# A change to a kernel

A Trainium2 kernel in raw Bass. Each change is traced through the code before it is run; then its result is given, and at the end why.

## The inputs

From the reference program:

~~~python
D_MODEL = 1024
BATCH = 1
SEQ = 128
DEPTH = 2
DEC_BATCH = 1
DEC_SEQ = 512
PAST_LEN = 128
GRID_W = 64
POOL_WINDOWS = (2, 4, 8, 16)
POOL_GROUPS = 4
POOL_GC = 128
POOL_WIDTH = POOL_GROUPS * POOL_GC
NA_HEADS = 8
NA_HEAD_DIM = 64
NA_WIDTH = NA_HEADS * NA_HEAD_DIM
NA_WIN_ROWS = 8
NA_WIN_COLS = 16
MLA_HEADS = 8
MLA_NOPE_DIM = 64
MLA_ROPE_DIM = 32
MLA_V_DIM = 64
MLA_QK_DIM = MLA_NOPE_DIM + MLA_ROPE_DIM
MLA_Q_LORA = 384
MLA_KV_LORA = 256
MLA_WIDTH = MLA_HEADS * MLA_V_DIM
N_BRANCHES = 3
BRANCH_WIDTH = 512
IN_SPLIT_SIZES = (POOL_WIDTH, NA_WIDTH, NA_WIDTH, NA_WIDTH, MLA_Q_LORA, MLA_KV_LORA, MLA_ROPE_DIM, N_BRANCHES * D_MODEL)
IN_COLS = POOL_WIDTH + 3 * NA_WIDTH + MLA_Q_LORA + MLA_KV_LORA + MLA_ROPE_DIM + N_BRANCHES * D_MODEL
N_GROUPS = 4
EXPERTS_PER_GROUP = 4
N_EXPERTS = N_GROUPS * EXPERTS_PER_GROUP
TOP_K = 2
EXPERT_FF = 256
ROPE_BASE = 10000.0
EPS = 1e-6
Q_BLOCK = 128
NEG_INF = -1e30
kernel_name = 'hybrid_diffusion_prefix_step'
~~~

The reference program's inputs, by name, type and shape:

~~~text
x_prompt: float32 [1, 128, 1024]
x_sample: float32 [1, 512, 1024]
cache_na_k: float32 [1, 2, 128, 8, 64]
cache_na_v: float32 [1, 2, 128, 8, 64]
cache_mla_ckv: float32 [1, 2, 128, 256]
cache_mla_kpe: float32 [1, 2, 128, 32]
c: float32 [1, 1024]
c_ctx: float32 [1024]
w_mod: float32 [2, 1024, 6144]
b_mod: float32 [2, 6144]
g_pre_mix: float32 [2, 1024]
g_post_mix: float32 [2, 1024]
g_pre_ffn: float32 [2, 1024]
g_post_ffn: float32 [2, 1024]
w_in: float32 [2, 1024, 5792]
w_pool: float32 [2, 4, 128, 128]
pool_scale: float32 [2, 512]
na_rpb: float32 [2, 8, 15, 31]
mla_q_norm: float32 [2, 384]
mla_w_uq: float32 [2, 384, 768]
mla_kv_norm: float32 [2, 256]
mla_w_ukv: float32 [2, 256, 1024]
w_branch: float32 [2, 3, 512, 1024]
w_out: float32 [2, 1024, 1024]
w_group_router: float32 [2, 1024, 4]
w_expert_router: float32 [2, 1024, 16]
w_exp_gate: float32 [2, 16, 1024, 256]
w_exp_up: float32 [2, 16, 1024, 256]
w_exp_down: float32 [2, 16, 256, 1024]
~~~

## The kernel

This version passes the check below. Parts that the changes do not touch are left out, as marked.

~~~python
import concourse.bass as bass
from concourse import mybir
from contextlib import ExitStack
F32 = mybir.dt.float32
U32 = mybir.dt.uint32
ALU = mybir.AluOpType
ACT = mybir.ActivationFunctionType
AX_X = mybir.AxisListType.X
ds = bass.ds
P = 128
D = 1024
KD = D // P
N_CTX, N_LAT = 128, 512
T = N_CTX + N_LAT
TT = T // P
N_CACHE = 128
KEYS = T + N_CACHE
KT = KEYS // P
DEPTH = 2
GW = 64
ROWS = N_LAT // GW
WIN = 16
NH, HD = 8, 64
NM = NH * HD // P
RD = 32
QKD = HD + RD
QL, KVL = 384, 256
QT, KVT = QL // P, KVL // P
LOW = QL + KVL + RD
MOD = 6 * D
NMOD = MOD // 512
EPS = 1e-6
NG, EG = 4, 4
NE = NG * EG
FF = 256
FT = FF // P
DR = 14
POOL_W = (2, 4, 8, 16)
PADT = 8 + N_CTX + 16 + N_LAT + 8
C_AT, L_AT = 8, 8 + N_CTX + 16
BLOCK = P
NB = (2 * T + NE * (BLOCK - 1)) // BLOCK
NB += NB % 2
NEG = -1e30
LEAST = -3e38
U_AT, NQ_AT, NK_AT, NV_AT, LOW_AT, G_AT = 0, 512, 1024, 1536, 2048, 2048 + LOW
NPAIR = 3
NSLOT = 3
SLOT = 4096
LAG_PT, LAG_PV = 2, 3
def attention_steps():
    return [(h, t) for h in range(NH) for t in range(TT)]
MERGE = [(m, n) for c in range(2) for n in range(3) for m in range(4 * c, 4 * c + 4)]
CONST_COLS = [("ident", P), ("tri", P), ("ones", P), ("mask", GW), ("rope", N_LAT), ("cos", 4 * RD), ("sin", 4 * RD),
              ("rev", TT * EG), ("tok", TT), ("blk", NB), ("edge", 4 * 16)]
MODS = [(j, 0) for j in range(4, NMOD)] + [(j, 1) for j in range(4)]
N_IN = 6
MOD_AT = {("na", 1, 0): 0, ("na", 3, 0): 1, ("na", 5, 0): 2, ("na", 7, 0): 3, ("ml", 1, 0): 4, ("ml", 3, 0): 5}
TAIL = [("y", 0), ("y", 1), ("ht", 0), ("y", 2), ("lg", 0), ("ht", 1), ("y", 3), ("lg", 1), ("ht", 2), ("y", 4),
        ("lg", 2), ("ht", 3), ("mod", 6), ("lg", 3), ("ht", 4), ("mod", 7), ("lg", 4), ("mod", 8), ("mod", 9),
        ("cnt", 0), ("mod", 10), ("mod", 11)]
def mod_before(n):
    return n - 1 if n < N_IN else n - 2 if n >= N_IN + 2 else None
# ... lines 64 to 72 left out
    def attention(kind):
        units = attention_steps()
        for i in range(len(units) + LAG_PV):
            if i < len(units):
                jobs.append((kind + "s", i))
                if (kind, *units[i]) in MOD_AT:
                    jobs.append(("mod", MOD_AT[(kind, *units[i])]))
            if 0 <= i - LAG_PT < len(units):
                jobs.append((kind + "t", i - LAG_PT))
# ... lines 82 to 88 left out
def plan_chunks():
    def mods(a, b):
        return [(("mod", n), ("mod", n)) for n in range(a, b)]
    chunks = [(("nk",), ("nk", NM - 1)), (("nv",), ("nv", TT - 1)), (("nq",), ("nq", NM - 1)), (("u",), ("u", NM - 1))]
    chunks += [(("low", 0), ("low", TT - 1)), (("low", 1), ("low", TT - 1))]
    chunks += mods(0, 4) + [(("ukv",), ("kn", NH - 1)), (("uq",), ("qm", NH - 1))] + mods(4, N_IN)
    for c in range(2):
        for n in range(3):
            chunks += [(("gate", c, n), ("gate", 4 * c + 3, n)), (("branch", c, n), ("branch", 4 * c + 3, n))]
    chunks += [(("out", 0), ("y", TT - 1)), (("out", 1), ("y", TT - 1))] + mods(N_IN, NMOD)
    return chunks
def bass_hybrid_step(nc, x0, k_cache_t, v_cache, ckv_cache_t, kpe_cache_t, c_t, mod_aux, w_mod, w_in, w_pool,
# ... lines 101 to 104 left out
    PAIR_OF = {key: i % NPAIR for i, key in enumerate(jobs)}
    USE_OF = {key: i // NPAIR + 1 for i, key in enumerate(jobs)}
    SLOT_OF = {key: i % NSLOT for i, (key, _) in enumerate(chunks)}
    FILL_OF = {key: i // NSLOT + 1 for i, (key, _) in enumerate(chunks)}
    with ExitStack() as ctx:
        sems = []
        def sem(name):
            s = ctx.enter_context(nc.semaphore(name))
            sems.append(s)
            return s
        def sb(name, shape, dt=F32):
            return ctx.enter_context(nc.sbuf_tensor(name, shape, dt))
        ring = sb("ring", [P, NSLOT * SLOT])
        hT = sb("hT", [P, KD * T])
        ysT = sb("ysT", [P, 2 * NM * T])
        NQ_W, T_W, NK_W, NV_W = NM * T, NH * DR * GW, NM * KEYS, KT * 512
        R1_W = NQ_W + T_W + NK_W + NV_W
        r1 = sb("r1", [P, R1_W])
# ... lines 123 to 133 left out
        def view(buf, at, n, **kw):
            v = buf[:, at:at + n]
            if kw:
                (name, size), = kw.items()
                v = v.rearrange(f"p ({name} z) -> p {name} z", **{name: size})
            return v
        xt = view(ysT, 0, TT * D, t=TT)
        bc1 = [view(u_sb, 0, 2 * D, a=2),
               view(r1, NQ_W + T_W + NK_W, 2 * D, a=2)]
# ... lines 143 to 173 left out
        assert NH * T + NH * KEYS + KT * 512 + 1024 <= R1_W and tail + 512 <= R1_W
        aux_na, aux_ml = view(ysT, NM * T + 2 * PADT, 1024), view(r1, R1_W - 1024, 1024)
        st_in = view(low_tm, T, 512)
        aux = [aux_na] * 4 + [aux_ml] * 2 + [view(low_tm, 0, 1024), view(low_t, 2 * D, 1024)] * 3
        modst = [st_in] * N_IN + [view(r1, tail, 512), view(pp, 2 * D, 512)] * 3
        w13 = [view(ring, (1 - s) * 6144, 4096) for s in range(2)]
        w2s = [view(ring, (1 - s) * 6144 + 4096, 2048) for s in range(2)]
        pro_w = [view(ring, i * SLOT, SLOT, k=KD) for i in range(3)] + [view(r1, 0, SLOT, k=KD)]
        pro_aux = view(r1, SLOT, 4 * 1024, a=4)
        pro_st = view(r1, 2 * SLOT, 4 * 512, a=4)
        xg = view(r1, 0, 2 * D, a=2)
        xgT = view(r1, 2 * D, 2 * D, a=2)
        yo = view(r1, 4 * D, 2 * D, a=2)
        sil = view(r1, 6 * D, 2 * FF, a=2)
        hid = view(r1, 6 * D + 2 * FF, 2 * FF, a=2)
        gb2 = view(u_sb, 0, 2 * D, a=2)
        picks = view(ysT, 0, 4 * D, a=4)
        assert 6 * D + 4 * FF <= (KD + NM + 4) * T
        at = 0
        where = {}
        for name, n in CONST_COLS:
            where[name] = (at, at + n)
            at += n
        def const(name):
            a, b = where[name]
            return cst[:, a:b]
# ... lines 200 to 204 left out
        def sm(n):
            a = sm_at[0]
            sm_at[0] += n
            assert sm_at[0] <= 1000
            return small[:, a:a + n]
        ss, rs, rstd = sm(8), sm(8), sm(8)
# ... lines 211 to 216 left out
        LG = NG + NE
        lg = sm(TT * LG).rearrange("p (t n) -> p t n", t=TT)
        def smt(n):
            return sm(TT * n).rearrange("p (t n) -> p t n", t=TT)
# ... lines 221 to 237 left out
        pair = [ctx.enter_context(nc.psum_tensor(f"pair{i}", [P, 1024], F32)) for i in range(NPAIR)]
        opair = ctx.enter_context(nc.psum_tensor("opair", [P, 1024], F32))
        MID = 512 - T // 2
        KMID = 512 - KEYS // 2
        LMID = 512 - LOW // 2
        mod_rows = nc.dram_tensor("mod_rows", [2, MOD], F32).ap()
        h2_rows = nc.dram_tensor("h2_rows", [T, D], F32).ap()
        slot_token = nc.dram_tensor("slot_token", [NB * BLOCK, 1], U32).ap()
        expert_out = nc.dram_tensor("expert_out", [NB * BLOCK, D], F32).ap()
        consts_in, x_copied, ids_zeroed, list_zeroed, rows_zeroed, cv_in, cv_ready = (
            ctx.enter_context(nc.semaphore(n)) for n in ("consts_in", "x_copied", "ids_zeroed", "list_zeroed", "rows_zeroed", "cv_in", "cv_ready"))
        pro_in = [ctx.enter_context(nc.semaphore(f"pro_in{i}")) for i in range(4)]
        pro_aux_in, pro_filled, pro_step, pro_rows, pro_stored = (
            ctx.enter_context(nc.semaphore(n)) for n in ("pro_aux_in", "pro_filled", "pro_step", "pro_rows", "pro_stored"))
        layer_done = ctx.enter_context(nc.semaphore("layer_done"))
        go = {e: ctx.enter_context(nc.semaphore("go_" + e)) for e in ("pe", "act", "dve", "pool")}
# ... lines 254 to 257 left out
        mod_row, bc_in, x_in = sem("mod_row"), sem("bc_in"), [sem(f"x_in{i}") for i in range(TT)]
        mod_stored = [sem(f"mod_stored{i}") for i in range(2)]
        bias_in, bias_masked, caches_in, small_in, kpe_in = (sem(n) for n in ("bias_in", "bias_masked", "caches_in", "small_in", "kpe_in"))
        pooled, pool_step, kpe_copied = (sem(n) for n in ("pooled", "pool_step", "kpe_copied"))
        dve_step, act_step = sem("dve_step"), sem("act_step")
        ms_ready, root_ready = sem("ms_ready"), sem("root_ready")
        sq_ready, h_ready = sem("sq_ready"), sem("h_ready")
        low_sq, low_ms, low_root, low_scaled = sem("low_sq"), sem("low_ms"), sem("low_root"), sem("low_scaled")
        caches_out, kpe_out = sem("caches_out"), sem("kpe_out")
        q_ready = sem("q_ready")
        biased, exped, scaled, pv_done, o_freed = (sem(n) for n in ("biased", "exped", "scaled", "pv_done", "o_freed"))
        merged, x2_in, gb_in, bc2_in = sem("merged"), sem("x2_in"), sem("gb_in"), sem("bc2_in")
        x2_new, h2_ready, h2_stored = sem("x2_new"), sem("h2_ready"), sem("h2_stored")
        routed_a, routed_b, chosen, slots_ready, list_in, blocks_ready = (
            sem(n) for n in ("routed_a", "routed_b", "chosen", "slots_ready", "list_in", "blocks_ready"))
        scattered, id_ready, ran_on = sem("scattered"), sem("id_ready"), sem("ran_on")
        xg_in = [sem(f"xg_in{i}") for i in range(2)]
        picked = [sem(f"picked{i}") for i in range(2)]
        up_in = [sem(f"up_in{i}") for i in range(2)]
        down_in = [sem(f"down_in{i}") for i in range(2)]
        t_filled, t_freed, h_filled, sil_ready, hid_ready, y_filled, y_read = (
            sem(n) for n in ("t_filled", "t_freed", "h_filled", "sil_ready", "hid_ready", "y_filled", "y_read"))
        yo_stored = [sem(f"yo_stored{i}") for i in range(2)]
        mixed, x_stored, sq3, ms3, root3 = (sem(n) for n in ("mixed", "x_stored", "sq3", "ms3", "root3"))
        def pair_for(eng, key):
            if USE_OF[key] > 1:
                eng.wait_ge(freed[PAIR_OF[key]], USE_OF[key] - 1)
            return pair[PAIR_OF[key]]
        def await_job(eng, key):
            eng.wait_ge(filled[PAIR_OF[key]], USE_OF[key])
            return pair[PAIR_OF[key]]
        def await_read(eng, key):
            eng.wait_ge(freed[PAIR_OF[key]], USE_OF[key])
        def await_mod_stored(eng, n):
            eng.wait_ge(mod_stored[n % 2], 16 * (n // 2 + 1))
        block = ctx.enter_context(nc.Block())
        @block.sync
        def _(sp):
# ... lines 296 to 301 left out
            sp.wait_ge(pro_rows, 4)
            sp.dma_start(mod_rows[:, 0:4 * 512].rearrange("r (b n) -> r b n", b=4), pro_st[0:2]).then_inc(pro_stored, 16)
            with sp.Fori(0, DEPTH) as L:
                def src(key):
# ... lines 306 to 321 left out
                    if kind == "gate":
                        c0 = G_AT + key[2] * D + key[1] * 512
                        return wl[:, :, c0:c0 + 512]
                    if kind == "branch":
                        w = w_branch[ds(L, 1)].rearrange("a n (k p) d -> p (a n k) d", p=P)
# ... lines 327 to 330 left out
                def store_mods(upto):
                    while stored[0] <= upto:
                        n = stored[0]
                        j = MODS[n][0]
                        sp.wait_ge(mod_row, n + 1)
                        sp.dma_start(mod_rows[:, j * 512:(j + 1) * 512], modst[n][0:2]).then_inc(mod_stored[n % 2], 16)
                        stored[0] += 1
                h2_out = h2_rows.rearrange("(t p) d -> p t d", p=P)
                for i, (key, _) in enumerate(chunks):
                    if i >= NSLOT:
                        before, last_reader = chunks[i - NSLOT]
                        await_job(sp, last_reader)
                        if before[0] == "mod":
                            store_mods(before[1])
                    if key[0] == "mod":
                        n = key[1]
                        j, ahead = MODS[n]
                        if mod_before(n) is not None:
                            store_mods(mod_before(n))
                        if n == 4:
# ... lines 351 to 390 left out
                    sp.sem_inc(go[e], 1)
        @block.scalar
        def _(act):
            act.wait_ge(cv_in, 16)
            nc.scalar.activation(cols[:, 0:2 * KD], cvraw, ACT.Silu).then_inc(cv_ready, 1)
            act.wait_ge(x_copied, 16)
            act.wait_ge(pro_stored, 16)
            with act.Fori(0, DEPTH) as L:
                def layer(t):
                    return t[ds(L, 1)]
                steps = [0]
                def chain(ins):
                    ins.then_inc(act_step, 1)
                    steps[0] += 1
                    act.wait_ge(act_step, steps[0])
                for t in range(TT):
                    act.dma_start(xt[:, t, :], x_res[t * P:(t + 1) * P, :]).then_inc(x_in[t], 16)
                for g in range(2):
                    for i, c0 in enumerate((D, 0)):
                        act.dma_start(bc1[g][:, i, :], mod_rows[g:g + 1, c0:c0 + D].partition_broadcast(P)).then_inc(bc_in, 16)
                act.dma_start(cols[:, 2 * KD:2 * KD + NM], layer(pool_scale).rearrange("a p n -> p (a n)")).then_inc(small_in, 16)
                act.dma_start(lown[:, 0:QT], layer(q_norm).rearrange("a p n -> p (a n)")).then_inc(small_in, 16)
                act.dma_start(lown[:, QT:QT + KVT], layer(kv_norm).rearrange("a p n -> p (a n)")).then_inc(small_in, 16)
                act.dma_start(view(wpool_sb, 0, NM * P, g=NM), layer(w_pool).rearrange("a g c d -> c (a g) d")).then_inc(small_in, 16)
                act.dma_start(view(router_sb, 0, KD * LG, k=KD), layer(w_router).rearrange("a (k p) n -> p (a k) n", p=P)).then_inc(small_in, 16)
                act.dma_start(nkT[:, :, T:KEYS], layer(k_cache_t).rearrange("a (m p) t -> p (a m) t", p=P)).then_inc(caches_in, 16)
                act.dma_start(nv[:, KT - 1, :], layer(v_cache).rearrange("a p n -> p (a n)")).then_inc(caches_in, 16)
                act.dma_start(ckvT[:, :, T:KEYS], layer(ckv_cache_t).rearrange("a (k p) t -> p (a k) t", p=P)).then_inc(caches_in, 16)
                act.dma_start(kpeT[HD:QKD, T:KEYS], layer(kpe_cache_t).rearrange("a p t -> p (a t)")).then_inc(caches_in, 16)
                tr = layer(rpb_rows).rearrange("a q h r c -> q (a h) r c")
                tb4 = tb.rearrange("p h (r c) -> p h r c", c=GW)
                act.dma_start(tb4[0:GW], tr[:, :, 1:1 + DR, :]).then_inc(bias_in, 16)
                act.dma_start(tb4[GW:P], tr[:, :, 0:DR, :]).then_inc(bias_in, 16)
                for t in range(TT):
                    act.wait_ge(x_in[t], 16)
                    nc.scalar.activation(hT[:, t * D:(t + 1) * D], xt[:, t, :],
                                         ACT.Square, accum_out=ss[:, t:t + 1]).then_inc(sq_ready, 1)
                    act.wait_ge(ms_ready, t + 1)
                    nc.scalar.activation(rs[:, t:t + 1], rs[:, t:t + 1], ACT.Sqrt).then_inc(root_ready, 1)
                for t in range(TT):
                    ps = await_job(act, ("xt", t))
                    nc.scalar.copy(h_t[:, :, t * P:(t + 1) * P], ps[:, :].rearrange("p (k c) -> p k c", k=KD))\
                        .then_inc(freed[PAIR_OF[("xt", t)]], 1)
                for m in range(NM):
                    ps = await_job(act, ("nk", m))
                    nc.scalar.copy(nkT[:, m, 0:T], ps[:, MID:MID + T]).then_inc(freed[PAIR_OF[("nk", m)]], 1)
                await_read(act, ("nk", NM - 1))
                act.dma_start(layer(o_nk_t).rearrange("a (m p) t -> p (a m) t", p=P), nkT[:, :, 0:N_CTX]).then_inc(caches_out, 16)
                await_read(act, ("nv", 0))
# ... lines 440 to 443 left out
                for t in range(TT):
# ... lines 445 to 447 left out
                    nc.scalar.activation(pp[:, QL:QL + KVL], ps[:, LMID + QL:LMID + QL + KVL], ACT.Square,
                                         accum_out=ss2[:, 2 * t + 1:2 * t + 2]).then_inc(low_sq, 1)
                    if t >= 2:
                        await_job(act, ("lowt", t - 2))
# ... lines 452 to 457 left out
                    act.wait_ge(low_ms, t + 1)
                    nc.scalar.activation(rs2[:, 2 * t:2 * t + 2], rs2[:, 2 * t:2 * t + 2], ACT.Sqrt).then_inc(low_root, 1)
                await_read(act, ("lowt", 0))
                act.dma_start(layer(o_ckv_t).rearrange("a (k p) t -> p (a k) t", p=P), ckvT[:, :, 0:N_CTX]).then_inc(caches_out, 16)
                units = attention_steps()
                def attention(kind, base):
                    for i in range(len(units) + LAG_PV):
# ... lines 465 to 471 left out
                        if i < len(units):
# ... lines 473 to 475 left out
                            if kind == "na" and t:
                                nc.scalar.activation(probs[i % 3][:, 0:n], probs[i % 3][:, 0:n], ACT.Exp,
                                                     bias=negms[i % 3], accum_out=rsums[i % 3]).then_inc(exped, 1)
                            else:
                                ps = pair[PAIR_OF[(kind + "s", i)]]
# ... lines 481 to 501 left out
                for g in range(2):
                    act.dma_start(gb1[:, g, :], mod_rows[g:g + 1, 2 * D:3 * D].partition_broadcast(P)).then_inc(gb_in, 16)
                for i, (m, n) in enumerate(MERGE):
                    ps = await_job(act, ("gate", m, n))
# ... lines 506 to 510 left out
                for g in range(2):
                    act.dma_start(bc2[:, 2 * g, :], mod_rows[g:g + 1, 4 * D:5 * D].partition_broadcast(P)).then_inc(bc2_in, 16)
                    act.dma_start(bc2[:, 2 * g + 1, :], mod_rows[g:g + 1, 3 * D:4 * D].partition_broadcast(P)).then_inc(bc2_in, 16)
                def tail_transposed(t):
                    ps = await_job(act, ("ht", t))
                    if t >= 2:
                        await_job(act, ("lg", t - 2))
                    nc.scalar.copy(h2T[:, t % 2, :], ps[:, :]).then_inc(freed[PAIR_OF[("ht", t)]], 1)
                def root(t, count):
                    act.wait_ge(ms3, count)
                    nc.scalar.activation(rs[:, t:t + 1], rs[:, t:t + 1], ACT.Sqrt).then_inc(root3, 1)
                for t in range(TT):
                    ps = await_job(act, ("y", t))
                    if t >= 2:
                        act.wait_ge(x2_new, t - 1)
                    nc.scalar.activation(yb[:, t % 2, :], ps[:, :], ACT.Square, accum_out=ss[:, t:t + 1]).then_inc(sq3, 1)
                    root(t, 2 * t + 1)
                    act.wait_ge(x2_new, t + 1)
                    if t >= 1:
                        act.wait_ge(sq3, 2 * t)
                    nc.scalar.activation(hT[:, 4 * D:5 * D], x2[:, t, :], ACT.Square,
                                         accum_out=ss[:, t:t + 1]).then_inc(sq3, 1)
                    root(t, 2 * t + 2)
                    if t:
# ... lines 535 to 542 left out
                for g in range(2):
                    act.dma_start(gb2[:, g, :], mod_rows[g:g + 1, 5 * D:6 * D].partition_broadcast(P)).then_inc(gb_in, 16)
                act.wait_ge(rows_zeroed, 16 * (NB - 2 * T // BLOCK))
                act.sem_inc(sil_ready, 1)
                act.sem_inc(y_read, 3)
                for s in range(2):
                    act.sem_inc(yo_stored[s], 16)
                out_blocks = expert_out.rearrange("(b p) d -> b p d", p=P)
                act.wait_ge(blocks_ready, 1)
                n_pairs = act.value_load(pair_count[0:1], min_val=1, max_val=NB // 2)
# ... lines 553 to 557 left out
                        act.wait_ge(yo_stored[s], it * 16 + 16)
                        nc.scalar.copy(yo[:, s, :], (pair[2], opair)[s][:, :]).then_inc(y_read, 1)
                        act.wait_ge(y_read, it * 2 + (s + 4))
                        act.dma_start(out_blocks[ds(it * 2 + s, 1)].rearrange("a p d -> p (a d)"), yo[:, s, :]).then_inc(yo_stored[s], 16)
                for t in range(TT):
                    act.wait_ge(mixed, t + 1)
                    nc.scalar.activation(hT[:, (t % 2) * D:(t % 2 + 1) * D], picks[:, 2 * (t % 2), :], ACT.Square,
                                         accum_out=ss[:, t:t + 1]).then_inc(sq3, 1)
                    root(t, 2 * TT + t + 1)
                    act.wait_ge(x2_new, TT + t + 1)
                    act.dma_start(x_res[t * P:(t + 1) * P, :], x2[:, t, :]).then_inc(x_stored, 16)
                act.wait_ge(x_stored, 16 * TT)
                act.wait_ge(root3, 3 * TT)
# ... lines 571 to 574 left out
        def _(dve):
            V = nc.vector
# ... lines 577 to 579 left out
            for i in range(4):
                dve.wait_ge(pro_filled, i + 1)
                V.scalar_tensor_tensor(out=pro_st[0:2, i, :], in0=pair[i // 2][0:2, (i % 2) * 512:(i % 2 + 1) * 512],
                                       scalar=float(i // 2), in1=pro_aux[0:2, i, 0:512],
# ... lines 584 to 586 left out
            with dve.Fori(0, DEPTH) as L:
                steps = [0]
                def link(ins):
                    ins.then_inc(dve_step, 1)
                    steps[0] += 1
                    dve.wait_ge(dve_step, steps[0])
                def mod_rows_of(n):
                    ps = await_job(dve, ("mod", n))
                    dve.wait_ge(aux_in[n % 2], 16 * (n // 2 + 1))
                    if mod_before(n) is not None:
                        await_mod_stored(dve, mod_before(n))
                    one = 1.0 if MODS[n][0] // 2 in (1, 4) else 0.0
                    V.scalar_tensor_tensor(out=modst[n][0:2], in0=ps[0:2, 0:512], scalar=one, in1=aux[n][0:2, 0:512],
                                           op0=ALU.add, op1=ALU.add).then_inc(freed[PAIR_OF[("mod", n)]], 1)
                    await_read(dve, ("mod", n))
                    V.tensor_tensor(modst[n][0:2], modst[n][0:2], aux[n][0:2, 512:1024], ALU.mult).then_inc(mod_row, 1)
                for t in range(TT):
                    dve.wait_ge(sq_ready, t + 1)
                    V.tensor_scalar(rs[:, t:t + 1], ss[:, t:t + 1], 1.0 / D, EPS, ALU.mult, ALU.add).then_inc(ms_ready, 1)
                    dve.wait_ge(root_ready, t + 1)
                    link(V.reciprocal(rstd[:, t:t + 1], rs[:, t:t + 1]))
                    if t == 0:
                        dve.wait_ge(bc_in, 64)
                    dve.wait_ge(x_in[t], 16)
                    rows = bc1[min(t, 1)]
                    if t >= 2:
                        await_job(dve, ("xt", t - 2))
                    link(V.scalar_tensor_tensor(out=hb[:, t % 2, :], in0=xt[:, t, :], scalar=rstd[:, t:t + 1],
                                                in1=rows[:, 0, :], op0=ALU.mult, op1=ALU.mult))
# ... lines 616 to 626 left out
                def low_transposed(t):
                    ps = await_job(dve, ("lowt", t))
                    tok = slice(t * P, (t + 1) * P)
                    V.tensor_tensor(cqT[:, :, tok], ps[:, 0:QL].rearrange("p (k c) -> p k c", k=QT),
                                    lown[:, 0:QT].unsqueeze(2).to_broadcast([P, QT, P]), ALU.mult)
                    V.tensor_tensor(ckvT[:, :, tok], ps[:, QL:QL + KVL].rearrange("p (k c) -> p k c", k=KVT),
                                    lown[:, QT:QT + KVT].unsqueeze(2).to_broadcast([P, KVT, P]), ALU.mult)
                    V.tensor_copy(kpeT[HD:QKD, tok], ps[HD:QKD, QL + KVL:QL + KVL + P])\
                        .then_inc(freed[PAIR_OF[("lowt", t)]], 1)
# ... lines 636 to 662 left out
                def attention(kind, base):
                    def maxima(i):
# ... lines 665 to 679 left out
                        else:
                            n = T if t else P
                            link(V.reduce_max(mxs[i % 2][:, 0:1], ps[:, MID:MID + n], AX_X))
                            V.tensor_scalar(negms[i % 3], mxs[i % 2][:, 0:1], -1.0 if kind == "na" else -QKD ** -0.5,
                                            None, ALU.mult).then_inc(biased, 1)
                    def normalise(i):
                        n = T if units[i][1] else P
                        h, t = units[i]
                        if kind == "na" and t:
                            dve.wait_ge(exped, h * (TT - 1) + t)
                        else:
                            await_read(dve, (kind + "s", i))
                        inv = rinv[:, i % 2:i % 2 + 1]
                        link(V.reciprocal(inv, rsums[i % 3]))
                        V.tensor_scalar(probs[i % 3][:, 0:n], probs[i % 3][:, 0:n], inv, None, ALU.mult)\
                            .then_inc(scaled, 1)
# ... lines 696 to 736 left out
                def inverse_root(t, count):
                    dve.wait_ge(sq3, count)
                    V.tensor_scalar(rs[:, t:t + 1], ss[:, t:t + 1], 1.0 / D, EPS, ALU.mult, ALU.add).then_inc(ms3, 1)
                    dve.wait_ge(root3, count)
                    link(V.reciprocal(rstd[:, t:t + 1], rs[:, t:t + 1]))
                def logits(t):
                    ps = await_job(dve, ("lg", t))
                    V.tensor_copy(lg[:, t, :], ps[:, 0:LG]).then_inc(freed[PAIR_OF[("lg", t)]], 1)
                dve.wait_ge(gb_in, 32)
                dve.wait_ge(x2_in, 16)
                for t in range(TT):
# ... lines 748 to 752 left out
                    await_read(dve, ("y", t))
                    V.tensor_tensor(x2[:, t, :], x2[:, t, :], yb[:, t % 2, :], ALU.add).then_inc(x2_new, 1)
                    inverse_root(t, 2 * t + 2)
                    if t == 0:
# ... lines 757 to 767 left out
                def wide(v, n=EG):
                    return v.to_broadcast([P, TT, n])
                rev = const("rev").rearrange("p (t n) -> p t n", t=TT)
                def first_max(values, mark, top):
                    link(V.tensor_tensor(mark, values, wide(top), ALU.is_equal))
                    link(V.tensor_tensor(w4, mark, rev, ALU.mult))
                    link(V.reduce_max(big, w4, AX_X))
                    link(V.tensor_tensor(mark, w4, wide(big), ALU.is_equal))
# ... lines 776 to 839 left out
                def transposed(b, s):
                    dve.wait_ge(t_filled, b + 3)
                    V.tensor_copy(xgT[:, s, :], pair[0][:, :]).then_inc(t_freed, 1)
                def hidden(b, s):
                    dve.wait_ge(sil_ready, b + 2)
                    V.tensor_tensor(hid[:, s, :], sil[:, s, :], pair[1][:, s * 512 + FF:s * 512 + 2 * FF], ALU.mult)\
                        .then_inc(hid_ready, 1)
# ... lines 847 to 853 left out
                    transposed(it * 2 + 2, 0)
                hidden(n_pairs * 2 - 2, 0)
                transposed(n_pairs * 2 - 1, 1)
                hidden(n_pairs * 2 - 1, 1)
                dve.wait_ge(gb_in, 64)
                def mix(t):
                    s = t % 2
                    a, b = picks[:, 2 * s, :], picks[:, 2 * s + 1, :]
                    dve.wait_ge(picked[s], 32 * (t // 2 + 1))
                    link(V.tensor_scalar(a, a, gate1[:, t, :], None, ALU.mult))
                    V.scalar_tensor_tensor(out=a, in0=b, scalar=gate2[:, t, :], in1=a, op0=ALU.mult, op1=ALU.add)\
                        .then_inc(mixed, 1)
                mix(0)
                for t in range(TT):
                    if t + 1 < TT:
                        mix(t + 1)
                    a = picks[:, 2 * (t % 2), :]
                    inverse_root(t, 2 * TT + t + 1)
                    link(V.scalar_tensor_tensor(out=a, in0=a, scalar=rstd[:, t:t + 1], in1=gb2[:, min(t, 1), :],
                                                op0=ALU.mult, op1=ALU.mult))
                    V.tensor_tensor(x2[:, t, :], x2[:, t, :], a, ALU.add).then_inc(x2_new, 1)
                dve.wait_ge(x2_new, 2 * TT)
                dve.sem_inc(layer_done, 1)
                dve.wait_ge(go["dve"], 1)
                dve.sem_clear(go["dve"])
        @block.gpsimd
        def _(pool):
            G = nc.gpsimd
            G.memset(src_ids, 0).then_inc(ids_zeroed, 1)
            pool.wait_ge(ids_zeroed, 1)
            with nc.allow_non_contiguous_dma(reason="four-byte rows"):
                pool.dma_start(slot_token.rearrange("(b p) o -> p (b o)", p=P), src_ids).then_inc(list_zeroed, 16)
            pool.wait_ge(list_zeroed, 16)
            pool.wait_ge(pro_filled, 4)
            full = expert_out.rearrange("(b p) d -> b p d", p=P)
            least = 2 * T // BLOCK
            for b in range(least, NB):
                pool.dma_start(full[b], zeros).then_inc(rows_zeroed, 16)
            pool.wait_ge(consts_in, 16)
            with pool.Fori(0, DEPTH) as L:
                steps = [0]
                def link(ins):
                    ins.then_inc(pool_step, 1)
                    steps[0] += 1
                    pool.wait_ge(pool_step, steps[0])
                pool.wait_ge(bias_in, 32)
                tbr = r1[:, NQ_W:NQ_W + T_W].rearrange("p (r c) -> p r c", c=GW)
                G.tensor_tensor(tbr, tbr, const("mask").unsqueeze(1).to_broadcast([P, NH * DR, GW]), ALU.add)\
                    .then_inc(bias_masked, 1)
                await_read(pool, ("u", NM - 1))
                await_job(pool, ("xt", TT - 1))
                edge = const("edge").rearrange("p (g a b) -> p g a b", g=NM, a=2)
                for g, w in enumerate(POOL_W):
# ... lines 907 to 926 left out
                for i in range(2 * TT):
                    pool.indirect_dma_start(slot_token, bass.IndirectOffsetOnAxis(ap=slot_ids[:, i:i + 1], axis=0),
                                            tok_ids[:, i % TT:i % TT + 1], None).then_inc(scattered, 16)
                pool.wait_ge(list_in, 16)
                pool.wait_ge(h2_stored, 16 * TT)
                pool.wait_ge(blocks_ready, 1)
                n_pairs = pool.value_load(pair_count[0:1], min_val=1, max_val=NB // 2)
                with pool.Fori(0, n_pairs) as it:
                    for s in range(2):
# ... lines 936 to 939 left out
                        pool.sem_inc(ran_on, 1)
                        pool.indirect_dma_start(xg[:, s, :], None, h2_rows,
                                                bass.IndirectOffsetOnAxis(ap=src_id[s], axis=0)).then_inc(xg_in[s], 16)
                for s in range(2):
                    pool.wait_ge(yo_stored[s], n_pairs * 16 + 16)
                pool.sem_inc(ran_on, 1)
                for t in range(TT):
                    if t >= 2:
                        pool.wait_ge(x2_new, TT + t - 1)
                    for k in range(2):
                        i = k * TT + t
                        pool.indirect_dma_start(picks[:, 2 * (t % 2) + k, :], None, expert_out,
                                                bass.IndirectOffsetOnAxis(ap=slot_ids[:, i:i + 1], axis=0))\
                            .then_inc(picked[t % 2], 16)
                pool.wait_ge(picked[0], 32 * 3)
                pool.wait_ge(picked[1], 32 * 2)
                pool.dma_reset()
                pool.sem_inc(layer_done, 1)
                pool.wait_ge(go["pool"], 1)
                pool.sem_clear(go["pool"])
        @block.tensor
        def _(pe):
            pe.wait_ge(cv_ready, 1)
            pe.wait_ge(consts_in, 16)
            for i in range(4):
                pe.wait_ge(pro_in[i], 16)
                for k in range(KD):
                    last = nc.tensor.matmul(pair[i // 2][0:2, (i % 2) * 512:(i % 2 + 1) * 512], cvec[:, k, :],
                                            pro_w[i][:, k, :], start=k == 0, stop=k == KD - 1)
                last.then_inc(pro_filled, 1)
            pe.wait_ge(pro_rows, 4)
            with pe.Fori(0, DEPTH) as L:
                def chunk(key, k, n):
                    pe.wait_ge(landed[SLOT_OF[key]], 16 * FILL_OF[key])
                    return view(ring, SLOT_OF[key] * SLOT, k * n, k=k)
                def mm(out, lhsT, rhs, first, last):
                    return nc.tensor.matmul(out, lhsT, rhs, start=first, stop=last, skip_group_check=True)
                def channels(key, w, c0, kt, rhs, width, at_, rows=P):
                    ps = pair_for(pe, key)
                    half = width // 2
                    for j in range(2):
                        for k in range(kt):
                            last = mm(ps[0:rows, at_ + j * half:at_ + (j + 1) * half], w[:, k, c0:c0 + rows],
                                      rhs[:, k, j * half:(j + 1) * half], k == 0, k == kt - 1)
                    last.then_inc(filled[PAIR_OF[key]], 1)
                def tokens(key, parts, kt, lhs, t):
                    ps = pair_for(pe, key)
                    for w, a, n in parts:
                        for k in range(kt):
                            last = mm(ps[:, a:a + n], lhs[:, k, t * P:(t + 1) * P], w[:, k, :], k == 0, k == kt - 1)
                    last.then_inc(filled[PAIR_OF[key]], 1)
                def turned(key, pieces):
                    ps = pair_for(pe, key)
                    for s, a in pieces:
                        last = nc.tensor.transpose(ps[0:s.shape[1], a:a + P], s, ident)
                    last.then_inc(filled[PAIR_OF[key]], 1)
                def modulate(n):
                    w = chunk(("mod", n), KD, 512)
                    ps = pair_for(pe, ("mod", n))
                    for k in range(KD):
                        last = mm(ps[0:2, 0:512], cvec[:, k, :], w[:, k, :], k == 0, k == KD - 1)
                    last.then_inc(filled[PAIR_OF[("mod", n)]], 1)
                for t in range(TT):
                    pe.wait_ge(h_ready, t + 1)
                    turned(("xt", t), [(hb[:, t % 2, k * P:(k + 1) * P], k * P) for k in range(KD)])
                await_read(pe, ("xt", TT - 1))
                w = chunk(("nk",), KD, 512)
                for m in range(NM):
# ... lines 1008 to 1018 left out
                def low_transposes(t):
                    pe.wait_ge(low_scaled, t + 1)
                    tm = ltm[:, t % 2, :]
                    pieces = [(tm[:, k * P:(k + 1) * P], k * P) for k in range(QT + KVT)]
                    pieces.append((tm[:, QL + KVL - HD:LOW], QL + KVL))
                    turned(("lowt", t), pieces)
# ... lines 1025 to 1047 left out
                    def transposes(i):
                        pe.wait_ge(scaled, base + i + 1)
                        n = TT if units[i][1] else 1
                        ps = pair_for(pe, (kind + "t", i))
                        for j in range(n):
                            last = nc.tensor.transpose(ps[:, j * P:(j + 1) * P], probs[i % 3][:, j * P:(j + 1) * P], ident)
                        last.then_inc(filled[PAIR_OF[(kind + "t", i)]], 1)
                    def values(i):
                        h, t = units[i]
                        await_read(pe, (kind + "t", i))
                        v = nv if kind == "na" else vm
                        p0, m = HD * (h % 2), n_pairs + h // 2
                        if i % (2 * TT) == 0 and m:
                            pe.wait_ge(o_freed, m)
                        keys = range(1, KT) if t else range(0, 1)
                        for j, kt in enumerate(keys):
                            last = mm(opair[p0:p0 + HD, t * P:(t + 1) * P], v[:, kt, h * HD:(h + 1) * HD],
                                      probT[i % 2][:, j * P:(j + 1) * P], j == 0, j == len(keys) - 1)
                        last.then_inc(pv_done, 1)
# ... lines 1067 to 1111 left out
                def out_tile(t):
                    tokens(("y", t), [(wa, 0, 512), (wb, 512, 512)], KD, mergedT, t)
                def tail_turn(t):
                    pe.wait_ge(h2_ready, t + 1)
                    turned(("ht", t), [(h2[:, t, k * P:(k + 1) * P], k * P) for k in range(KD)])
                def tail_logits(t):
                    await_read(pe, ("ht", t))
                    ps = pair_for(pe, ("lg", t))
                    for k in range(KD):
                        last = mm(ps[:, 0:LG], h2T[:, t % 2, k * P:(k + 1) * P], router_sb[:, k * LG:(k + 1) * LG],
                                  k == 0, k == KD - 1)
                    last.then_inc(filled[PAIR_OF[("lg", t)]], 1)
                def count_chosen(_):
                    pe.wait_ge(chosen, 1)
                    ps = pair_for(pe, ("cnt", 0))
                    cf = chs.rearrange("p t n -> p (t n)")
                    mm(ps[:, 0:TT * NE], tri, cf, True, True)
                    mm(ps[:, 128:128 + TT * NE], ones, cf, True, True).then_inc(filled[PAIR_OF[("cnt", 0)]], 1)
# ... lines 1130 to 1141 left out
                def gathered(b, s, rnd):
                    pe.wait_ge(xg_in[s], rnd * 16 + 16)
                    pe.wait_ge(t_freed, b + 1)
                    for k in range(KD):
                        last = nc.tensor.transpose(pair[0][:, k * P:(k + 1) * P], xg[:, s, k * P:(k + 1) * P], ident)
                    last.then_inc(t_filled, 1)
                def up(b, s, rnd):
                    pe.wait_ge(up_in[s], rnd * 32 + 32)
                    pe.wait_ge(t_freed, b + 2)
                    pe.wait_ge(hid_ready, b + 2)
                    for j in range(2 * FT):
                        w = w13[s][:, (j // FT) * 2048:(j // FT + 1) * 2048].rearrange("p (k f) -> p k f", k=KD)
                        for k in range(KD):
                            last = mm(pair[1][:, s * 512 + j * P:s * 512 + (j + 1) * P],
                                      w[:, k, (j % FT) * P:(j % FT + 1) * P], xgT[:, s, k * P:(k + 1) * P],
                                      k == 0, k == KD - 1)
                    last.then_inc(h_filled, 1)
                def down(b, s, rnd):
                    pe.wait_ge(down_in[s], rnd * 16 + 16)
                    pe.wait_ge(hid_ready, b + 4)
                    pe.wait_ge(y_read, b + 2)
                    out = (pair[2], opair)[s]
                    for j in range(2):
                        for k in range(FT):
                            last = mm(out[:, j * 512:(j + 1) * 512], hid[:, s, k * P:(k + 1) * P],
                                      w2s[s][:, k * D + j * 512:k * D + (j + 1) * 512], k == 0, k == FT - 1)
                    last.then_inc(y_filled, 1)
# ... lines 1169 to 1186 left out
def kernel(**inputs):
# ... lines 1188 to 1223 left out
    c0 = np.clip(np.arange(GW) - WIN // 2, 0, GW - WIN)
# ... lines 1225 to 1234 left out
    tiled = {
# ... lines 1236 to 1239 left out
        "rev": np.tile(np.arange(EG, 0, -1), (P, TT)),
        "tok": np.arange(TT)[None] * P + p[:, None], "blk": np.tile(np.arange(NB), (P, 1)),
# ... lines 1242 to 1244 left out
    tiled["edge"] = np.tile(np.concatenate([w / (np.clip(t + w - w // 2, 0, n) - np.clip(t - w // 2, 0, n)) for w in POOL_W]), (P, 1))
# ... lines 1246 to 1251 left out
    for name, v in ar.items():
        v = np.ascontiguousarray(v)
        arrays["in_" + name] = v
        args[name] = nc.dram_tensor("in_" + name, v.shape, mb.dt.from_np(v.dtype), kind="ExternalInput").ap()
    for name, shape in outs.items():
        args[name] = nc.dram_tensor("out_" + name, shape, mb.dt.float32, kind="ExternalOutput").ap()
# ... lines 1258 to 1265 left out
~~~

## The check

Each version is built for the chip and then run in the instruction-level simulator with its race detector on. The run must end, and the outputs must be finite and agree with the reference within bounds. A version can fail by a data race, a semaphore race, a deadlock, NaN or inf, wrong values, a read of memory that it has not written, or a refusal by the build. The simulator fills memory that was never written with NaN and refuses most reads of bytes that still belong to an earlier tile.

## Change 1, to the kernel above

~~~diff
--- before.py
+++ after.py
@@ -187,7 +187,7 @@
         sil = view(r1, 6 * D, 2 * FF, a=2)
         hid = view(r1, 6 * D + 2 * FF, 2 * FF, a=2)
         gb2 = view(u_sb, 0, 2 * D, a=2)
-        picks = view(ysT, 0, 4 * D, a=4)
+        picks = [view(ysT, 2 * t * D, 2 * D, a=2) if t < 2 else view(r1, 2 * (t - 2) * D, 2 * D, a=2) for t in range(TT)]
         assert 6 * D + 4 * FF <= (KD + NM + 4) * T
         at = 0
         where = {}
@@ -272,7 +272,7 @@
             sem(n) for n in ("routed_a", "routed_b", "chosen", "slots_ready", "list_in", "blocks_ready"))
         scattered, id_ready, ran_on = sem("scattered"), sem("id_ready"), sem("ran_on")
         xg_in = [sem(f"xg_in{i}") for i in range(2)]
-        picked = [sem(f"picked{i}") for i in range(2)]
+        picked = [sem(f"picked{i}") for i in range(TT)]
         up_in = [sem(f"up_in{i}") for i in range(2)]
         down_in = [sem(f"down_in{i}") for i in range(2)]
         t_filled, t_freed, h_filled, sil_ready, hid_ready, y_filled, y_read = (
@@ -335,6 +335,11 @@
                         sp.wait_ge(mod_row, n + 1)
                         sp.dma_start(mod_rows[:, j * 512:(j + 1) * 512], modst[n][0:2]).then_inc(mod_stored[n % 2], 16)
                         stored[0] += 1
+                sp.wait_ge(pro_stored, 16)
+                for g in range(2):
+                    for i, c0 in enumerate((D, 0)):
+                        sp.dma_start(bc1[g][:, i, :], mod_rows[g:g + 1, c0:c0 + D].partition_broadcast(P)).then_inc(bc_in, 16)
+                sp.wait_ge(x_in[TT - 1], 16)
                 h2_out = h2_rows.rearrange("(t p) d -> p t d", p=P)
                 for i, (key, _) in enumerate(chunks):
                     if i >= NSLOT:
@@ -394,7 +399,6 @@
             act.wait_ge(cv_in, 16)
             nc.scalar.activation(cols[:, 0:2 * KD], cvraw, ACT.Silu).then_inc(cv_ready, 1)
             act.wait_ge(x_copied, 16)
-            act.wait_ge(pro_stored, 16)
             with act.Fori(0, DEPTH) as L:
                 def layer(t):
                     return t[ds(L, 1)]
@@ -405,14 +409,18 @@
                     act.wait_ge(act_step, steps[0])
                 for t in range(TT):
                     act.dma_start(xt[:, t, :], x_res[t * P:(t + 1) * P, :]).then_inc(x_in[t], 16)
-                for g in range(2):
-                    for i, c0 in enumerate((D, 0)):
-                        act.dma_start(bc1[g][:, i, :], mod_rows[g:g + 1, c0:c0 + D].partition_broadcast(P)).then_inc(bc_in, 16)
                 act.dma_start(cols[:, 2 * KD:2 * KD + NM], layer(pool_scale).rearrange("a p n -> p (a n)")).then_inc(small_in, 16)
                 act.dma_start(lown[:, 0:QT], layer(q_norm).rearrange("a p n -> p (a n)")).then_inc(small_in, 16)
                 act.dma_start(lown[:, QT:QT + KVT], layer(kv_norm).rearrange("a p n -> p (a n)")).then_inc(small_in, 16)
                 act.dma_start(view(wpool_sb, 0, NM * P, g=NM), layer(w_pool).rearrange("a g c d -> c (a g) d")).then_inc(small_in, 16)
                 act.dma_start(view(router_sb, 0, KD * LG, k=KD), layer(w_router).rearrange("a (k p) n -> p (a k) n", p=P)).then_inc(small_in, 16)
+                for t in range(TT):
+                    act.wait_ge(x_in[t], 16)
+                    nc.scalar.activation(hT[:, t * D:(t + 1) * D], xt[:, t, :],
+                                         ACT.Square, accum_out=ss[:, t:t + 1]).then_inc(sq_ready, 1)
+                    act.wait_ge(ms_ready, t + 1)
+                    nc.scalar.activation(rs[:, t:t + 1], rs[:, t:t + 1], ACT.Sqrt).then_inc(root_ready, 1)
+                act.wait_ge(pro_stored, 16)
                 act.dma_start(nkT[:, :, T:KEYS], layer(k_cache_t).rearrange("a (m p) t -> p (a m) t", p=P)).then_inc(caches_in, 16)
                 act.dma_start(nv[:, KT - 1, :], layer(v_cache).rearrange("a p n -> p (a n)")).then_inc(caches_in, 16)
                 act.dma_start(ckvT[:, :, T:KEYS], layer(ckv_cache_t).rearrange("a (k p) t -> p (a k) t", p=P)).then_inc(caches_in, 16)
@@ -421,12 +429,6 @@
                 tb4 = tb.rearrange("p h (r c) -> p h r c", c=GW)
                 act.dma_start(tb4[0:GW], tr[:, :, 1:1 + DR, :]).then_inc(bias_in, 16)
                 act.dma_start(tb4[GW:P], tr[:, :, 0:DR, :]).then_inc(bias_in, 16)
-                for t in range(TT):
-                    act.wait_ge(x_in[t], 16)
-                    nc.scalar.activation(hT[:, t * D:(t + 1) * D], xt[:, t, :],
-                                         ACT.Square, accum_out=ss[:, t:t + 1]).then_inc(sq_ready, 1)
-                    act.wait_ge(ms_ready, t + 1)
-                    nc.scalar.activation(rs[:, t:t + 1], rs[:, t:t + 1], ACT.Sqrt).then_inc(root_ready, 1)
                 for t in range(TT):
                     ps = await_job(act, ("xt", t))
                     nc.scalar.copy(h_t[:, :, t * P:(t + 1) * P], ps[:, :].rearrange("p (k c) -> p k c", k=KD))\
@@ -561,7 +563,7 @@
                         act.dma_start(out_blocks[ds(it * 2 + s, 1)].rearrange("a p d -> p (a d)"), yo[:, s, :]).then_inc(yo_stored[s], 16)
                 for t in range(TT):
                     act.wait_ge(mixed, t + 1)
-                    nc.scalar.activation(hT[:, (t % 2) * D:(t % 2 + 1) * D], picks[:, 2 * (t % 2), :], ACT.Square,
+                    nc.scalar.activation(hT[:, (t % 2) * D:(t % 2 + 1) * D], picks[t][:, 0, :], ACT.Square,
                                          accum_out=ss[:, t:t + 1]).then_inc(sq3, 1)
                     root(t, 2 * TT + t + 1)
                     act.wait_ge(x2_new, TT + t + 1)
@@ -857,9 +859,8 @@
                 hidden(n_pairs * 2 - 1, 1)
                 dve.wait_ge(gb_in, 64)
                 def mix(t):
-                    s = t % 2
-                    a, b = picks[:, 2 * s, :], picks[:, 2 * s + 1, :]
-                    dve.wait_ge(picked[s], 32 * (t // 2 + 1))
+                    a, b = picks[t][:, 0, :], picks[t][:, 1, :]
+                    dve.wait_ge(picked[t], 32)
                     link(V.tensor_scalar(a, a, gate1[:, t, :], None, ALU.mult))
                     V.scalar_tensor_tensor(out=a, in0=b, scalar=gate2[:, t, :], in1=a, op0=ALU.mult, op1=ALU.add)\
                         .then_inc(mixed, 1)
@@ -867,7 +868,7 @@
                 for t in range(TT):
                     if t + 1 < TT:
                         mix(t + 1)
-                    a = picks[:, 2 * (t % 2), :]
+                    a = picks[t][:, 0, :]
                     inverse_root(t, 2 * TT + t + 1)
                     link(V.scalar_tensor_tensor(out=a, in0=a, scalar=rstd[:, t:t + 1], in1=gb2[:, min(t, 1), :],
                                                 op0=ALU.mult, op1=ALU.mult))
@@ -884,7 +885,7 @@
             with nc.allow_non_contiguous_dma(reason="four-byte rows"):
                 pool.dma_start(slot_token.rearrange("(b p) o -> p (b o)", p=P), src_ids).then_inc(list_zeroed, 16)
             pool.wait_ge(list_zeroed, 16)
-            pool.wait_ge(pro_filled, 4)
+            await_job(pool, ("nk", 0))
             full = expert_out.rearrange("(b p) d -> b p d", p=P)
             least = 2 * T // BLOCK
             for b in range(least, NB):
@@ -944,15 +945,13 @@
                     pool.wait_ge(yo_stored[s], n_pairs * 16 + 16)
                 pool.sem_inc(ran_on, 1)
                 for t in range(TT):
-                    if t >= 2:
-                        pool.wait_ge(x2_new, TT + t - 1)
                     for k in range(2):
                         i = k * TT + t
-                        pool.indirect_dma_start(picks[:, 2 * (t % 2) + k, :], None, expert_out,
+                        pool.indirect_dma_start(picks[t][:, k, :], None, expert_out,
                                                 bass.IndirectOffsetOnAxis(ap=slot_ids[:, i:i + 1], axis=0))\
-                            .then_inc(picked[t % 2], 16)
-                pool.wait_ge(picked[0], 32 * 3)
-                pool.wait_ge(picked[1], 32 * 2)
+                            .then_inc(picked[t], 16)
+                for t in range(TT):
+                    pool.wait_ge(picked[t], 32)
                 pool.dma_reset()
                 pool.sem_inc(layer_done, 1)
                 pool.wait_ge(go["pool"], 1)
~~~

### Trace

1. The hunks in order.
 - `picks` becomes five views, t = 0, 1 in `ysT` and t = 2..4 in `r1`.
 - `picked` grows from 2 to 5 semaphores.
 - SP gains a wait on `pro_stored`, the four `bc1` DMAs and a wait on `x_in[4]`.
 - ACT loses its pre-loop `pro_stored` wait and the `bc1` DMAs. The square/root loop moves ahead of the cache and bias DMAs, with the `pro_stored` wait between.
 - The ACT, DVE and Pool uses of `picks` and `picked` are re-indexed, and Pool's `x2_new` wait goes.
 - Pool's prologue waits for job `("nk", 0)` instead of `pro_filled` 4.

2. Bounds of the new views. t=0 is `ysT` 0..2048 and t=1 is 2048..4096, the old range. t=2 is `r1` 0..2048, t=3 is 2048..4096 and t=4 is 4096..6144. These coincide with `xg`, `xgT` and `yo`. `sil` starts at 6144, so it is clear. `R1_W` = 2560+7168+3072+3072 = 15872, so all are in bounds. The assert keeps the expert buffers, which end at 7168, below 10240, so the new views add no address to what the expert phase already overwrites.

3. Can a gather into `r1` overtake expert work? Before its gathers Pool runs `pool.wait_ge(yo_stored[s], n_pairs * 16 + 16)` for both s. The initial credit is 16 and each pair adds 16, so the target is met only by the last store of each side. That store follows `wait_ge(y_read, it * 2 + (s + 4))`, and hence the copy from PSUM. The last `down` waits for `hid_ready`, which follows `up`, and `up` reads `xgT`. The last reads of `xg` are transposes with `t_filled`, before DVE's `t_freed`, which `up` awaits. Matmuls complete in program order, as the Trainium skill's TensorE page states. All three old buffers are dead by then. ACT's pair-loop lines are partly left out, but the wait numbers printed match.

4. Counts on `picked`. Each t gets k = 0, 1, so 32. `dve.wait_ge(picked[t], 32)` is the full total, so no partial sum from another tile can meet it. That agrees with the DMA page: only full increments mean landed data. Pool waits for all five at 32 before `layer_done`. They come from `sem`, so they join the list `sems`, as the old two did. Three more come out of the 256 on the core, of which some are reserved.

5. Was the removed `x2_new` wait still needed? It guarded reuse of slot t % 2. Now t = 2 writes `r1`, and no two tiles share a view. DVE `mix(t+1)` writes only `picks[t+1]`; ACT squares `picks[t][:, 0, :]` after `mixed` t+1. The final scale of `a` follows `root3` at 2*TT+t+1, which follows that square. ACT alternates `hT` scratch alone. Closed for t = 0, 2 and 4 alike.

6. SP's `bc1` loads in layer 0: `sp.wait_ge(pro_stored, 16)` comes first, so `mod_rows` columns 0..2047 have landed. `bc_in` totals 4*16 = 64, what DVE awaits at t = 0. `bc1[1]` is `r1` 12800..14848, away from `pro_st` at 8192..10240.

7. Layer 1: `pro_stored` was made outside `sem` and raised once before the loop; it stays at 16. SP reads rows written by mods 8..11 (j = 0..3). ACT used to read them only after SP's `go`, so SP's completion waits must sit before that point, in left-out lines. `bc1[0]` covers `gb2` in `u_sb`; DVE signals `layer_done` after `x2_new` 2*TT, so its reads are over. Later stores to the same `mod_rows` columns follow `mod_row`, produced by DVE after it waited for `bc_in` 64.

8. Could SP's `x_in[4]` wait lock up? ACT issues all five x loads after `x_copied`, with no wait on SP work in the same pass of the loop. ACT at t = 0 needs `ms_ready` 1, given by DVE from `sq_ready`. At t = 1 DVE must have finished tile 0, which needs `bc_in` 64 from SP, itself issued before SP's chunk work. At t = 2 DVE awaits `("xt", 0)`, filled by PE with no ring chunk. At t = 4 it awaits `("xt", 2)`, pair 2, first use. `("xt", 3)` needs a freed pair 0 from ACT's later copies, but DVE never awaits it in this loop. So ACT leaves, and nothing in its loop needs caches or bias.

9. What now runs before `pro_stored` on ACT? The x loads write `ysT`; the small loads write `cols` from 16 up, `lown`, `wpool_sb` and `router_sb`; squares write `hT`, `ss` and `rs`. Printed prologue buffers are `ring` and `r1` 0..10240. The Silu writes `cols` 0..15, disjoint. The placement of `cvraw`, `wpool_sb` and `router_sb` is left out; no printed line aliases them with what changed.

10. Caches and bias do hit prologue memory: `tbr` is `r1` 2560..9728, over `pro_w[3]`, `pro_aux` and `pro_st`. The moved `act.wait_ge(pro_stored, 16)` precedes these DMAs. `pro_stored` follows `pro_rows` 4, after PE and DVE finished. Closed. Pool's masking still awaits `bias_in` 32.

11. Pool's new prologue wait. If jobs open with xt 0..4, nk 0 is job 5: pair 2, use 2 (job order partly left out). PE fills it from `hT` and the first chunk, after ACT reads all xt. Nothing there on the printed lines needs Pool. The job is in layer 0, and layer end needs Pool's `layer_done`, so the count cannot be cleared under the wait. ACT's `rows_zeroed` wait stands, so zero rows still precede block stores. The writer of `zeros` is left out; no printed line writes such a buffer.

12. DMA legality: `partition_broadcast` from SP is a plain HBM to SBUF copy, as it was from ACT; the indirect gathers remain on Pool with SBUF destinations.

13. Forecast: nothing certain or possible was found. The riskiest access is the gather of t = 2..4 over `xg`, `xgT` and `yo`, closed by the `yo_stored` wait at `n_pairs * 16 + 16`. Residual doubt lies in the unseen placement of `cvraw` and `zeros`. A pass is expected.

Verdict before the run: it passes the check (chance of passing: 83 in 100).

### Result

The version passed the check.

## Why change 1 passed

A near version failed with a data race:

~~~text
RaceCondition: Single-core race (core 0)
WRITE(r1) without proper synchronization with prior op READ(r1) which is PE instruction #30, but this WRITE is only synchronized with PE instructions through #0. The current op is SDMA packets on HWDGE queue of Activation (qActDynamicHW) engines 0,1,2,3,4,5,6,7,8,9,10,11,12,13,14,15 (#14 on engine 0).
Prior Instruction I-3166 :  PE Matmult out=[dt.float32@pair1_set+512:[[1024, 2], [1, 512]]] in=[dt.float32@r1_set+2560:[[15872, 128], [1, 512]], dt.float32@cols_set+10:[[29, 128], [1, 2]]] start_tensor_calc=False stop_tensor_calc=False tile_size=(128, 32) tile_position=(0, 0) 
[cut]
~~~

From that version to this one:

~~~diff
--- before.py
+++ after.py
@@ -415,4 +415,11 @@
                 act.dma_start(view(wpool_sb, 0, NM * P, g=NM), layer(w_pool).rearrange("a g c d -> c (a g) d")).then_inc(small_in, 16)
                 act.dma_start(view(router_sb, 0, KD * LG, k=KD), layer(w_router).rearrange("a (k p) n -> p (a k) n", p=P)).then_inc(small_in, 16)
+                for t in range(TT):
+                    act.wait_ge(x_in[t], 16)
+                    nc.scalar.activation(hT[:, t * D:(t + 1) * D], xt[:, t, :],
+                                         ACT.Square, accum_out=ss[:, t:t + 1]).then_inc(sq_ready, 1)
+                    act.wait_ge(ms_ready, t + 1)
+                    nc.scalar.activation(rs[:, t:t + 1], rs[:, t:t + 1], ACT.Sqrt).then_inc(root_ready, 1)
+                act.wait_ge(pro_stored, 16)
                 act.dma_start(nkT[:, :, T:KEYS], layer(k_cache_t).rearrange("a (m p) t -> p (a m) t", p=P)).then_inc(caches_in, 16)
                 act.dma_start(nv[:, KT - 1, :], layer(v_cache).rearrange("a p n -> p (a n)")).then_inc(caches_in, 16)
@@ -423,10 +430,4 @@
                 act.dma_start(tb4[0:GW], tr[:, :, 1:1 + DR, :]).then_inc(bias_in, 16)
                 act.dma_start(tb4[GW:P], tr[:, :, 0:DR, :]).then_inc(bias_in, 16)
-                for t in range(TT):
-                    act.wait_ge(x_in[t], 16)
-                    nc.scalar.activation(hT[:, t * D:(t + 1) * D], xt[:, t, :],
-                                         ACT.Square, accum_out=ss[:, t:t + 1]).then_inc(sq_ready, 1)
-                    act.wait_ge(ms_ready, t + 1)
-                    nc.scalar.activation(rs[:, t:t + 1], rs[:, t:t + 1], ACT.Sqrt).then_inc(root_ready, 1)
                 for t in range(TT):
                     ps = await_job(act, ("xt", t))
~~~

The place most easily broken is the prologue's hold on `r1`. `pro_w[3]` is `r1` 0..4096, `pro_aux` 4096..8192 and `pro_st` 8192..10240. ACT's bias DMAs write into that range, since the bias table covers 2560..9728; no printed line places a cache load there. The change drops ACT's pre-loop `act.wait_ge(pro_stored, 16)`. What keeps the order is the same wait, now before the `nkT` load, helped by the square loop in front of it. That loop's `ms_ready` comes from DVE after its four `pro_filled` waits, so PE has finished; `pro_stored` also covers SP's DMA read of `pro_st`.

The near version had neither in front of these DMAs. Its message names a PE matmul reading `r1_set+2560` with `cols_set+10` into `pair1_set+512`: `pro_w[3]`, k = 5, since 5 × 512 = 2560. The unsynchronized write is an ACT-queue DMA, likely the bias load, as `tbr` starts at `NQ_W` = 2560; the message does not name its source. PE was ordered only "through #0".

The rule comes from the message and the code: a DMA may overwrite a buffer only after a wait or an explicit drain that its last readers precede, apart from DMA reads by earlier packets of the same ring. The new `picks` views over `xg`, `xgT` and `yo` rest on Pool's `yo_stored` wait at `n_pairs * 16 + 16`.

The trace in hindsight. Step 10 decided it: it found the prologue buffers under the bias table and named the moved `pro_stored` wait, which the near version lacked together with the square loop in front of it. Step 13 ranked the `picks` gathers as riskiest; step 3 closes those too. Step 10 overstates one point: its "Caches" also hitting prologue memory has no printed line behind it, and if `nkT` follows the bias table at 9728, its cache columns start at 9728 + 640 = 10368, above 10240. The bias table alone carries the hazard. Step 4's remark about 256 semaphores has no printed total behind it. Steps 7, 9 and 11 lean on left-out lines: SP's waits before `go`, the placement of `cvraw`, `wpool_sb` and `router_sb`, the job order, and the writer of `zeros`. The pass settles these doubts for the simulator's check only; the chip was not run.

To carry over. When a semaphore wait before a loop is removed so that loads can start early, list every DMA on that queue that writes memory the prologue still reads, and check that a wait covering all those readers, DMA reads from other rings included, stands before the first such DMA.
